# A change to a kernel

A Trainium2 kernel in Tile. Each change is traced through the code before it is run; then its result is given, and at the end why.

## The reference

~~~python
import jax, jax.numpy as jnp
from jax import lax
import numpy as np
D_MODEL = 1024
BATCH = 1
SEQ = 2048
DEPTH = 1
N_META = 16
ATT_HEADS = 16
HEAD_DIM = 64
ATT_WIDTH = ATT_HEADS * HEAD_DIM
POOL_WINDOWS = (2, 4, 8, 16)
POOL_GROUPS = len(POOL_WINDOWS)
POOL_WIDTH = D_MODEL
POOL_GROUP_WIDTH = POOL_WIDTH // POOL_GROUPS
MIX_WIDTH = ATT_WIDTH + POOL_WIDTH
Q_BLOCK = 128
LN_EPS = 1e-5
DEEPNORM_ALPHA = (2.0 * DEPTH) ** 0.25
DEEPNORM_BETA = (8.0 * DEPTH) ** -0.25
SPLITS = (ATT_WIDTH, 2 * ATT_WIDTH, 3 * ATT_WIDTH, 3 * ATT_WIDTH + ATT_HEADS,
          4 * ATT_WIDTH + ATT_HEADS, 4 * ATT_WIDTH + ATT_HEADS + POOL_WIDTH)
IN_COLS = 4 * ATT_WIDTH + ATT_HEADS + 2 * POOL_WIDTH
kernel_name = 'hybrid_fox_pool_deepnorm_layer'
def layer_norm(x, g, b):
    x32 = x.astype(jnp.float32)
    mu = jnp.mean(x32, axis=-1, keepdims=True)
    var = jnp.mean(jnp.square(x32 - mu), axis=-1, keepdims=True)
    y = (x32 - mu) * lax.rsqrt(var + LN_EPS) * g.astype(jnp.float32) + b.astype(jnp.float32)
    return y.astype(x.dtype)
def forgetting_attention(q, k, v, f_logit, b_forget):
    B, L, _ = q.shape
    q = q.reshape(B, L, ATT_HEADS, HEAD_DIM)
    k = k.reshape(B, L, ATT_HEADS, HEAD_DIM)
    v = v.reshape(B, L, ATT_HEADS, HEAD_DIM)
    log_f = jax.nn.log_sigmoid(f_logit.astype(jnp.float32) + b_forget.astype(jnp.float32))
    c = jnp.cumsum(log_f, axis=1)
    c_k = jnp.transpose(c, (0, 2, 1))
    key_pos = jnp.arange(L)
    scale = HEAD_DIM ** -0.5
    def attend(q_blk, c_blk, q_pos):
        s = jnp.einsum('bqhd,bkhd->bhqk', q_blk, k).astype(jnp.float32) * scale
        s = s + jnp.transpose(c_blk, (0, 2, 1))[..., :, None] - c_k[:, :, None, :]
        mask = key_pos[None, :] <= q_pos[:, None]
        s = jnp.where(mask[None, None], s, -jnp.inf)
        p = jax.nn.softmax(s, axis=-1).astype(v.dtype)
        return jnp.einsum('bhqk,bkhd->bqhd', p, v)
    o_meta = attend(q[:, :N_META], c[:, :N_META], jnp.arange(N_META))
    n_blk = (L - N_META) // Q_BLOCK
    q_blocks = jnp.moveaxis(q[:, N_META:].reshape(B, n_blk, Q_BLOCK, ATT_HEADS, HEAD_DIM), 1, 0)
    c_blocks = jnp.moveaxis(c[:, N_META:].reshape(B, n_blk, Q_BLOCK, ATT_HEADS), 1, 0)
    pos_blocks = (N_META + jnp.arange(n_blk * Q_BLOCK)).reshape(n_blk, Q_BLOCK)
    o_real = lax.map(lambda args: attend(*args), (q_blocks, c_blocks, pos_blocks))
    o_real = jnp.moveaxis(o_real, 0, 1).reshape(B, n_blk * Q_BLOCK, ATT_HEADS, HEAD_DIM)
    o = jnp.concatenate([o_meta, o_real], axis=1)
    return o.reshape(B, L, ATT_WIDTH)
def multiscale_pool(u, w_pool, pool_scale):
    B, L, _ = u.shape
    u32 = u.astype(jnp.float32)
    cs = jnp.pad(jnp.cumsum(u32, axis=1), ((0, 0), (1, 0), (0, 0)))
    t = jnp.arange(L)
    outs = []
    for gi, w in enumerate(POOL_WINDOWS):
        sl = slice(gi * POOL_GROUP_WIDTH, (gi + 1) * POOL_GROUP_WIDTH)
        csg = cs[:, :, sl]
        hi = csg[:, 1:]
        lo = jnp.pad(csg[:, :L + 1 - w], ((0, 0), (w - 1, 0), (0, 0)))
        cnt = jnp.minimum(t + 1, w).astype(jnp.float32)[None, :, None]
        outs.append((hi - lo) / cnt - u32[:, :, sl])
    d = jnp.stack(outs, axis=2)
    y = jnp.einsum('blgc,gce->blge', d, w_pool.astype(jnp.float32))
    y = y.reshape(B, L, POOL_WIDTH) * pool_scale.astype(jnp.float32)
    return y.astype(u.dtype)
def hybrid_layer(x, w_in, b_forget, w_pool, pool_scale, w_out, ln_g, ln_b):
    h = jnp.einsum('bld,dc->blc', x, w_in)
    q, k, v, f_logit, g_att, u, g_pool = jnp.split(h, SPLITS, axis=-1)
    a = forgetting_attention(q, k, v, f_logit, b_forget) * jax.nn.silu(g_att)
    p = multiscale_pool(u, w_pool, pool_scale) * jax.nn.silu(g_pool)
    y = jnp.einsum('blc,cd->bld', jnp.concatenate([a, p], axis=-1), w_out)
    return layer_norm(DEEPNORM_ALPHA * x + y, ln_g, ln_b)
def setup_inputs(seed: int = 0) -> dict:
    key = jax.random.key(seed)
    ks = jax.random.split(key, 13)
    f32 = jnp.float32
    x = jax.random.normal(ks[0], (BATCH, SEQ, D_MODEL), f32)
    meta_tokens = jax.random.normal(ks[1], (N_META, D_MODEL), f32)
    ln_in_g = 1.0 + 0.02 * jax.random.normal(ks[2], (D_MODEL,), f32)
    ln_in_b = 0.02 * jax.random.normal(ks[3], (D_MODEL,), f32)
    w_in = jax.random.normal(ks[4], (DEPTH, D_MODEL, IN_COLS), f32) * D_MODEL ** -0.5
    b_forget = (jnp.linspace(1.0, 6.0, ATT_HEADS, dtype=f32)[None, :]
                + 0.1 * jax.random.normal(ks[5], (DEPTH, ATT_HEADS), f32))
    w_pool = jax.random.normal(ks[6], (DEPTH, POOL_GROUPS, POOL_GROUP_WIDTH, POOL_GROUP_WIDTH), f32) * POOL_GROUP_WIDTH ** -0.5
    pool_scale = 1.0 + 0.1 * jax.random.normal(ks[7], (DEPTH, POOL_WIDTH), f32)
    w_out = jax.random.normal(ks[8], (DEPTH, MIX_WIDTH, D_MODEL), f32) * (MIX_WIDTH ** -0.5 * DEEPNORM_BETA)
    ln_g = 1.0 + 0.02 * jax.random.normal(ks[9], (DEPTH, D_MODEL), f32)
    ln_b = 0.02 * jax.random.normal(ks[10], (DEPTH, D_MODEL), f32)
    return {'x': x, 'meta_tokens': meta_tokens, 'ln_in_g': ln_in_g, 'ln_in_b': ln_in_b,
            'w_in': w_in, 'b_forget': b_forget, 'w_pool': w_pool, 'pool_scale': pool_scale,
            'w_out': w_out, 'ln_g': ln_g, 'ln_b': ln_b}
def reference(x, meta_tokens, ln_in_g, ln_in_b, w_in, b_forget, w_pool, pool_scale, w_out, ln_g, ln_b):
    B = x.shape[0]
    meta = jnp.broadcast_to(meta_tokens[None].astype(x.dtype), (B, N_META, D_MODEL))
    h = jnp.concatenate([meta, x], axis=1)
    h = layer_norm(h, ln_in_g, ln_in_b)
    for layer in range(DEPTH):
        h = hybrid_layer(h, w_in[layer], b_forget[layer], w_pool[layer], pool_scale[layer],
                         w_out[layer], ln_g[layer], ln_b[layer])
    return h[:, N_META:]
_drawn_inputs = setup_inputs
def setup_inputs(seed=0):
    import zlib
    import numpy as np
    out = dict(_drawn_inputs(seed))
    spreads = {}
    factors = {'meta_tokens': 8.0,
     'ln_in_g': 2.731,
     'ln_in_b': 2.931,
     'pool_scale': 3.182,
     'ln_g': 2.85,
     'ln_b': 2.921}
    for name, (base, spread) in spreads.items():
        noise = np.random.default_rng([zlib.crc32(name.encode()), seed]).standard_normal(out[name].shape)
        drawn = base * np.exp(spread * noise) if base else spread * noise
        out[name] = __import__('jax').numpy.asarray(drawn.astype(out[name].dtype))
    for name, factor in factors.items():
        out[name] = (out[name] * factor).astype(out[name].dtype)
    return out
~~~

## The kernel

This version passes the check below. Parts that the changes do not touch are left out, as marked.

~~~python
from collections import deque
from contextlib import ExitStack
import concourse.bass as bass
import concourse.tile as tile
from concourse import mybir
from concourse._compat import with_exitstack
from concourse.masks import make_identity
F32 = mybir.dt.float32
F32R = mybir.dt.float32r
BF16 = mybir.dt.bfloat16
AF = mybir.ActivationFunctionType
ALU = mybir.AluOpType
AX = mybir.AxisListType
P = 128
NM = 16
T = 2048
L = NM + T
D = 1024
KT = D // P
H = 16
DH = 64
NKT = 17
NEG = -1.0e30
EPS = 1e-5
ALPHA = 2.0 ** 0.25
WINDOWS = (2, 4, 8, 16)
CHUNKS = [(0, 416), (416, 828), (828, 1240), (1240, 1652), (1652, 2064)]
IN_ORDER = ("PE", "DVE", "Activation", "Pool")
DRAM = bass.MemoryType.DRAM
PSUM = bass.MemoryType.PSUM
def f32(ap):
    return ap.bitcast(F32)
# ... lines 33 to 53 left out
):
    nc = tc.nc
    last_on = {}
    def in_order(ins):
        raw = ins.ins
        e = str(raw.engine).split(".")[-1]
        if e in IN_ORDER:
            if e in last_on:
                tc.add_manual_dep(
                    raw, last_on[e].name,
                    mybir.DependencyInfo(mybir.DependencyClass.NoSync, mybir.DependencyReason.DATA),
                    reason="order",
                )
            last_on[e] = raw
        return ins
    class Ordered:
        def __init__(self, eng):
            self.eng = eng
        def __getattr__(self, name):
            f = getattr(self.eng, name)
            def call(*a, **k):
                return in_order(f(*a, **k))
            return call
# ... lines 77 to 85 left out
    def dma(out, in_):
        out, in_ = out[tuple(slice(None) for _ in out.shape)], in_[tuple(slice(None) for _ in in_.shape)]
        nc.sync.dma_start(
            out.bitcast(F32) if out.dtype == F32R else out, in_.bitcast(F32) if in_.dtype == F32R else in_
        )
    def mm3(ps, ah, al, bh, bl, first, last):
        mm(ps, ah, bh, start=first, stop=False)
        mm(ps, ah, bl, start=False, stop=False)
        mm(ps, al, bh, start=False, stop=last)
    def split(hi, lo, src, lo_eng=None):
        nc.scalar.copy(out=hi, in_=src)
        (lo_eng or nc.vector).tensor_tensor(out=lo, in0=src, in1=f32(hi), op=ALU.subtract)
    dram = ctx.enter_context(tc.tile_pool(name="dram", bufs=1, space=DRAM))
    def dtile(name, shape, dt):
        return dram.tile(shape, dt, tag=name, name=name)
# ... lines 101 to 118 left out
    def pool(stack, name, **k):
        if k.get("space") is not DRAM:
            k["reuse_waits"] = "tile"
        return stack.enter_context(tc.tile_pool(name=name, bufs=1, **k))
    cpool = pool(ctx, "cpool", side="right")
    ident = cpool.tile([P, P], F32, tag="ident", name="ident")
    make_identity(mk_ident, ident)
    identb = cpool.tile([P, P], BF16, tag="identb", name="identb")
    nc.vector.tensor_copy(identb, ident)
    mask_q = cpool.tile([P, P], BF16, tag="mask_q", name="mask_q")
# ... lines 129 to 133 left out
    mask_k = cpool.tile([P, P], BF16, tag="mask_k", name="mask_k")
# ... lines 135 to 139 left out
    mask_c = cpool.tile([P, NM], BF16, tag="mask_c", name="mask_c")
# ... lines 141 to 149 left out
    eps_t = cpool.tile([P, 1], F32, tag="eps_t", name="eps_t")
    nc.vector.memset(eps_t, EPS)
    bf_t = cpool.tile([H, 1], F32, tag="bf_t", name="bf_t")
    dma(bf_t, b_forget)
    psc_t = cpool.tile([P, 8], F32, tag="psc_t", name="psc_t")
    dma(psc_t, pool_scale)
    def bcast_row(dst, src):
        dma(dst, src[None, :].broadcast_to([P, D]))
    wfr = cpool.tile([P, KT, 48], F32R, tag="wfr", name="wfr")
# ... lines 159 to 161 left out
    hh = htp.tile([P, KT, L], F32R, tag="hh", name="hh")
    hl = htp.tile([P, KT, L], F32R, tag="hl", name="hl")
    psd = pool(phase_a, "psd", space=PSUM, side="right")
    def dense():
        return psd.tile([P, 512], F32, tag="d", name="d", bufs=2)
# ... lines 167 to 169 left out
    with ExitStack() as vscope:
# ... lines 171 to 173 left out
        def wslot(kind):
            if kind == "wst":
                return vpool.tile([P, 512], F32, tag="wst", name="wst", bufs=3)
            return vpool.tile([P, 512], F32R, tag=kind, name=kind, bufs=KT + 1)
        def vslot():
            return vpool.tile([P, 8 * P], F32R, tag="vs", name="vs", bufs=2)
        g_bc = lnp.tile([P, D], F32, tag="g_bc", name="g_bc")
        b_bc = lnp.tile([P, D], F32, tag="b_bc", name="b_bc")
        xts = {}
        def ln_load(i):
            n = NM if i < 0 else P
            xt = lnp.tile([P, D], F32, tag="xt", name="xt", bufs=4)
            dma(xt[:n], meta if i < 0 else x[P * i : P * (i + 1), :])
            xts[i] = xt
        def ln_norm(i):
            n = NM if i < 0 else P
            xt = xts[i]
            st = lnp.tile([P, 2, 6], F32, tag="bst", name="bst", bufs=2)
            for k in range(2):
                nc.vector.bn_stats(out=st[:n, k, :], in_=xt[:n, 512 * k : 512 * (k + 1)])
            mv = lnp.tile([P, 2], F32, tag="mv", name="mv", bufs=2)
            nc.vector.bn_aggr(out=mv[:n], in_=st[:n])
            rs = lnp.tile([P, 1], F32, tag="rs", name="rs", bufs=2)
            nc.scalar.activation(out=rs[:n], in_=mv[:n, 1:2], func=AF.Sqrt, bias=eps_t[:n])
            nc.vector.reciprocal(rs[:n], rs[:n])
            nb = lnp.tile([P, 1], F32, tag="nb", name="nb", bufs=2)
# ... lines 200 to 209 left out
        def ln_turn(i):
            n = NM if i < 0 else P
            xt = xts.pop(i)
            c0 = 0 if i < 0 else NM + P * i
            for q in range(2):
                tp = pst.tile([P, 4, P], F32, tag="tr", name="tr", bufs=2)
                for k in range(4):
                    nc.tensor.transpose(
                        tp[:, k, :n], xt[:n, P * (4 * q + k) : P * (4 * q + k + 1)], ident[:n, :n]
                    )
                dst = (slice(None), slice(4 * q, 4 * q + 4), slice(c0, c0 + n))
                split(hh[dst], hl[dst], tp[:, :, :n])
        def wv_load(half, kt):
            st = wslot("wst")
            dma(st, wv[half, kt])
            return st
        def wv_split(st):
            h_, l_ = wslot("wvh"), wslot("wvl")
            split(h_, l_, st)
            return h_, l_
# ... lines 230 to 242 left out
        def fuse_load(g, dh):
            us = []
            if dh == 0:
                us.append(wslot("wst"))
                dma(us[0].rearrange("p (k e) -> p k e", k=2), wpool[g])
            for k in range(2):
                us.append(wslot("wst"))
                dma(us[-1], wut[2 * g + k][:, 512 * dh : 512 * (dh + 1)])
            return us
        def fuse_split(us):
            r = []
            for u in us:
                h_, l_ = wslot("wvh"), wslot("wvl")
                split(h_, l_, u)
                r.append((h_, l_))
            return r
# ... lines 259 to 276 left out
        wfs = vpool.tile([P, KT, H], F32, tag="wfs", name="wfs")
# ... lines 278 to 334 left out
    def w_load(src):
        st = wq.tile([P, KT, P], F32, tag="wst", name="wst")
        dma(st, src)
        return st
    def w_slots():
        return [wq.tile([P, KT, P], F32R, tag=t, name=t, bufs=2) for t in ("wh", "wl")]
    def w_split(st):
        wh, wl = w_slots()
        split(wh, wl, st, nc.gpsimd)
        return wh, wl
    fp = pool(qscope, "fp")
    tri = fp.tile([P, 16, 8], F32, tag="tri", name="tri")
# ... lines 347 to 355 left out
    ones = fp.tile([P, 1], F32, tag="ones", name="ones")
    nc.vector.memset(ones, 1.0)
    for c0, c1 in CHUNKS:
# ... lines 359 to 363 left out
        zc = fp.tile([H, 416], F32, tag="zc", name="zc")
# ... lines 365 to 369 left out
    FW = L // 8
    zf = fp.tile([P, FW], F32, tag="zf", name="zf")
    dma(zf, fd.rearrange("h (s t) -> (h s) t", s=8))
    af = fp.tile([P, FW], F32, tag="af", name="af")
    uf = fp.tile([P, FW], F32, tag="uf", name="uf")
    lf = fp.tile([P, FW], F32, tag="lf", name="lf")
    off = fp.tile([P, 1], F32, tag="off", name="off")
# ... lines 377 to 396 left out
    def forget_end():
        tp = pst.tile([P, 4, P], F32, tag="tr", name="tr", bufs=2)
        mm(tp[:, 0, 0:1], tri.rearrange("p a b -> p (a b)"), zf[:, FW - 1 : FW], start=True, stop=True)
        nc.vector.tensor_copy(off, tp[:, 0, 0:1])
        nc.vector.tensor_scalar(
            out=zf, in0=zf, scalar1=off, scalar2=-1.0, op0=ALU.add, op1=ALU.mult
        )
        ch = fp.tile([P, FW], F32R, tag="af", name="ch")
        cl = fp.tile([P, FW], F32R, tag="uf", name="cl")
        split(ch, cl, zf)
        for t, d in ((0, ch), (1, cl)):
            dma(cd[t].rearrange("h (s t) -> (h s) t", s=8), d)
    ka = qp.tile([66, L], F32R, tag="ka", name="ka")
    qa = qp.tile([66, L], F32R, tag="qa", name="qa")
# ... lines 411 to 413 left out
    def tick():
        sched["steps"] -= 1
        if not pend:
            sched["credit"] = 0.0
            return
        sched["credit"] += max(0.3, len(pend) / max(sched["steps"], 1) if sched["tail"] else 0.0)
        while pend and sched["credit"] >= 1.0:
            sched["credit"] -= 1.0
            pend.popleft()()
    later = []
    def proj(w, c0, c1):
        ps = dense()
        for k in range(KT):
            mm3(
                ps[:, : c1 - c0], w[0][:, k], w[1][:, k], hh[:, k, c0:c1], hl[:, k, c0:c1],
                k == 0, k == KT - 1,
            )
            tick()
        if later:
            later.pop()()
        return ps[:, : c1 - c0]
    def max_piece(mx, i, p):
        lo, hi = max(112, 1024 * p), min(1024 * (p + 1), P * i + 256)
        base = 1024 * p
        def go():
            ps = psm.tile([P, 1024], F32, tag="mx", name="mx", bufs=2)
# ... lines 440 to 454 left out
    def max_end(h, mx):
        def go():
            nc.vector.tensor_tensor(
                out=mx[:, 0, 7:16], in0=mx[:, 0, 7:16], in1=mx[:, 1, 7:16], op=ALU.max
            )
            nc.vector.tensor_tensor(
                out=mx[:, 0, 15:16], in0=mx[:, 0, 15:16], in1=mx[:, 2, 15:16], op=ALU.max
            )
        def go2():
            tp = pst.tile([P, 4, P], F32, tag="tr", name="tr", bufs=2)
            nc.tensor.transpose(tp[:NM, 0, :], mx[:, 0, :], ident)
            mh = qp.tile([NM, P], F32R, tag="mh", name="mh")
            ml = qp.tile([NM, P], F32R, tag="ml", name="ml")
            nc.scalar.activation(out=mh, in_=tp[:NM, 0, :], func=AF.Copy, scale=-1.0)
            nc.vector.scalar_tensor_tensor(
                out=ml, in0=tp[:NM, 0, :], scalar=-1.0, in1=f32(mh),
                op0=ALU.mult, op1=ALU.subtract,
            )
            dma(md[h][0], mh)
            dma(md[h][1], ml)
        return [nothing, go, nothing, nothing, go2]
    def qk_job(h, w, mid):
        mx = qp.tile([P, 3, NM], F32, tag="mxs", name="mxs", bufs=2)
# ... lines 478 to 480 left out
        for ci, (c0, c1) in enumerate(CHUNKS):
# ... lines 482 to 487 left out
            lo = qp.tile([P, 416], F32R, tag="lo", name="lo", bufs=2)
# ... lines 489 to 510 left out
    def gp_job(c, w, mid):
        for j in range(4):
            ps = proj(w, NM + 512 * j, NM + 512 * (j + 1))
            if j == 0:
                sg = qp.tile([P, T], F32, tag="sg", name="sg")
            nc.scalar.activation(out=sg[:, 512 * j : 512 * (j + 1)], in_=ps, func=AF.Silu)
            if j == 1:
                mid()
        sg_cur[0] = sg
    def ga_job(c, w, mid):
        for j in range(4):
            ps = proj(w, NM + 512 * j, NM + 512 * (j + 1))
            st = wq.tile([P, 512], F32, tag="gst", name="gst", bufs=2)
            nc.scalar.activation(out=st, in_=ps, func=AF.Silu)
            dma(gd[c][:, 512 * j : 512 * (j + 1)], st)
            if j == 1:
                mid()
    def u_job(c, w, mid):
# ... lines 529 to 531 left out
        for ci, (c0, c1) in enumerate(CHUNKS):
            n = c1 - c0
            ps = proj(w, c0, c1)
            u = qp.tile([P, NM + 416], F32, tag="u", name="u", bufs=2)
# ... lines 536 to 539 left out
                nc.scalar.copy(out=u[:, 0:NM], in_=prev[:, prev_n : prev_n + NM])
            prev, prev_n = u, n
            s = u
            k = 1
            while k < win:
                first = first + k
                tag = "s" if 2 * k < win else "sl"
                nx = qp.tile([P, NM + 416], F32, tag=tag, name="s", bufs=2)
                nc.gpsimd.tensor_tensor(
                    out=nx[:, first : NM + n], in0=s[:, first : NM + n],
                    in1=s[:, first - k : NM + n - k], op=ALU.add,
                )
                s = nx
                k *= 2
            o0 = 2 * NM if c0 == 0 else NM
            t0 = c0 + o0 - NM - NM
            m = NM + n - o0
            def finish(s=s, u=u, n=n, o0=o0, t0=t0, m=m):
                nc.vector.scalar_tensor_tensor(
                    out=s[:, o0 : NM + n], in0=s[:, o0 : NM + n], scalar=1.0 / win,
                    in1=u[:, o0 : NM + n], op0=ALU.mult, op1=ALU.subtract,
                )
                nc.vector.scalar_tensor_tensor(
                    out=s[:, o0 : NM + n], in0=s[:, o0 : NM + n], scalar=psc_t[:, c : c + 1],
                    in1=sg[:, t0 : t0 + m], op0=ALU.mult, op1=ALU.mult,
                )
                ph = qp.tile([P, 416], F32R, tag="ph", name="ph", bufs=2)
                pl = qp.tile([P, 416], F32R, tag="pl", name="pl", bufs=2)
                split(ph[:, :m], pl[:, :m], s[:, o0 : NM + n], nc.gpsimd)
                dma(xmix["p", "h"][c, :, t0 : t0 + m], ph[:, :m])
                dma(xmix["p", "l"][c, :, t0 : t0 + m], pl[:, :m])
            later.append(finish)
            if ci == 1:
                mid()
    others = []
    for c in range(8):
        others.append((gp_job, c, wgp[c]))
        others.append((u_job, c, None))
    for c in range(8):
        others.append((ga_job, c, wga[c]))
    jobs = [others.pop(0), others.pop(0)]
    for h in range(H):
        jobs.append((qk_job, h, wqk[h]))
        while len(others) > 3 and 24 - len(others) < 2 + (h + 1) * 19 // 15:
            jobs.append(others.pop(0))
    jobs += others
    last_qk = max(n for n, j in enumerate(jobs) if j[0] is qk_job)
    sched["tail"] = False
    def fetch(n):
        if n < len(jobs) and jobs[n][2] is not None:
            return w_load(jobs[n][2])
        return None
    def ready(n, st):
        if st is not None:
            return w_split(st)
        w = w_slots()
        for t in range(2):
            dma(w[t], wupd[jobs[n][1]][t])
        return w
    cur = ready(0, fetch(0))
    state = {"st": fetch(1)}
    def nothing():
        pass
    pend.extend([nothing] * 3 + [forget_chain] + [nothing] * 5 + [forget_end])
    def run_jobs(n0, n1):
        for n in range(n0, n1):
            fn, a, _ = jobs[n]
            def mid():
                if n + 1 < len(jobs):
                    state["w"] = ready(n + 1, state["st"])
                    state["st"] = fetch(n + 2)
            w = state.get("w") or cur
            if fn is not qk_job:
                m = n
                steps = 0
                while m < len(jobs) and jobs[m][0] is not qk_job:
                    steps += 40 if jobs[m][0] is u_job else 32
                    m += 1
                sched["steps"] = steps + KT
                sched["tail"] = True
            fn(a, w, mid)
    run_jobs(0, last_qk + 2)
    while pend:
        pend.popleft()()
    qscope.close()
    scope_t.close()
    scope_m.close()
    phase_b = ExitStack()
    kvs = [pool(phase_b, "kv0"), None]
    pss = pool(phase_b, "pss", space=PSUM)
    kas, kbs, vts = [], [], []
    def kv_set(pl, s):
        ka = pl.tile([68, L], F32R, tag=f"ka{s}", name="ka")
        kb = pl.tile([P, L], F32R, tag=f"kb{s}", name="kb")
        vt = pl.tile([P, NKT - 1, P + 2], F32R, tag=f"vt{s}", name="vt")
        vc = pl.tile([P, 4, P + 2], F32R, tag=f"vc{s}", name="vc")
        nc.gpsimd.memset(f32(ka[0:2, :]), 1.0)
        nc.gpsimd.memset(f32(vc[96:P]), 0.0)
        for v in (vt, vc):
            nc.gpsimd.memset(f32(v[:, :, P : P + 2]), 1.0)
        kas.append(ka)
        kbs.append(kb)
        vts.append((vt, vc))
    kv_set(kvs[0], 0)
    zo = kvs[0].tile([P, DH + 2], F32R, tag="zo", name="zo")
    nc.vector.memset(f32(zo[:, 0:DH]), 0.0)
    nc.vector.memset(f32(zo[:, DH:]), 1.0)
    NQ = 3
    qas = []
    for s in range(NQ):
        qa = kvs[0].tile([68, 512], F32R, tag=f"qa{s}", name="qa")
        nc.vector.memset(f32(qa[0:4, :]), 1.0)
        qas.append(qa)
    loaded = {h: 0 for h in range(H)}
    def load_kv(h, i):
        ka, kb, (vt, vc) = kas[h % 2], kbs[h % 2], vts[h % 2]
        half, h8 = divmod(h, 8)
        if i == loaded[h]:
            loaded[h] += 1
            c0, c1 = 512 * i + (NM if i else 0), 512 * (i + 1) + NM
            dma(ka[2:4, c0:c1], cd[:, h, c0:c1])
            dma(ka[4:68, c0:c1], khd[h][:, c0:c1])
            dma(kb[0:DH, c0:c1], khd[h][:, c0:c1])
            dma(kb[DH:P, c0:c1], lod[h][DH:P, c0:c1])
            dma(vt[:, 4 * i : 4 * i + 4, 0:P], vd[half][h8, :, 4 * i : 4 * i + 4, :])
            dma(vc[P - NM : P, i, 0:P], vd[half][h8, :NM, 4 * i + 4, :])
    seqn = [(h, j) for h in range(H - 2) for j in range(4)]
    seqn += [(h, j) for j in range(3, -1, -1) for h in (H - 2, H - 1)]
    NB = len(seqn)
    qt = {}
    def load_q(n):
        h, j = seqn[n]
        qa = qas[n % NQ]
        qb = kvs[0].tile([P, 512], F32R, tag="qb", name="qb", bufs=NQ)
        sl = slice(NM + 512 * j, NM + 512 * (j + 1))
        dma(qa[0:2, :], md[h][:, 4 * j : 4 * j + 4, :].rearrange("a t q -> a (t q)"))
        dma(qa[4:68, :], qhd[h][:, sl])
        dma(qb[0:DH, :], lod[h][0:DH, sl])
        dma(qb[DH:P, :], qhd[h][:, sl])
        qt[n] = (qa, qb)
    last_use = {h: max(n for n, t in enumerate(seqn) if t[0] == h) for h in range(H)}
    first_use = {h: min(n for n, t in enumerate(seqn) if t[0] == h) for h in range(H)}
    kvq = deque()
    for n, (h, j) in enumerate(seqn):
        kvq.extend((h, i) for i in range(4) if i <= j and (h, i) not in kvq)
    fetched = [0]
    def prefetch(n, nv):
        k = 0
        while kvq:
            h, i = kvq[0]
            near = any(t[0] == h and t[1] >= i for t in seqn[n : n + 2])
            if h >= 2 and last_use[h - 2] >= nv or (k and not near) or first_use[h] > n + 5:
                break
            load_kv(h, i)
            kvq.popleft()
            k += 1
        while fetched[0] < min(NB, n + 3):
            load_q(fetched[0])
            fetched[0] += 1
    load_kv(0, 0)
    load_q(0)
    fetched[0] = 1
    kvq.popleft()
    run_jobs(last_qk + 2, len(jobs))
    phase_a.close()
    phase_w = ExitStack()
    bw = pool(phase_w, "bw", side="right")
    gt = pool(phase_w, "gt", side="right")
    psd1 = pool(phase_b, "psd1", space=PSUM)
    pso = pool(phase_b, "pso", space=PSUM)
    bp = pool(phase_b, "bp")
    kv_set(bp, 1)
    wsl = {}
    def wo_load(pl, half, n, k):
        st = pl.tile([P, 512], F32, tag="wst", name="wst", bufs=4)
        dma(st, wout[8 * half + k, :, 512 * n : 512 * (n + 1)])
        return st
    def wo_split(pl, half, n, k, st, eng=None):
        wh = pl.tile([P, 512], F32R, tag="wh", name="wh", bufs=KT)
        wl = pl.tile([P, 512], F32R, tag="wl", name="wl", bufs=KT)
        split(wh, wl, st, eng)
        wsl[half, n, k] = (wh, wl)
    def load_x(pl, half, tt, bufs=2):
        xs = []
        for part in "hl":
            t = pl.tile([P, 8, P], F32R, tag="x" + part, name="x" + part, bufs=bufs)
            dma(t, xmix[half, part][:, :, P * tt : P * (tt + 1)].rearrange("c p t -> p c t"))
            xs.append(t)
        return xs
    def wo_task(args):
        def a():
            st = wo_load(bw, *args)
            todo_late.append((state["round"] + 2, lambda: wo_split(bw, *args, st, nc.gpsimd)))
        return a
    wtasks = deque(wo_task((1, 0, k)) for k in range(KT))
    todo_late = deque()
    def out_tiles(half, n, tiles, base, scale, after_w):
        nxt = load_x(bw, "ap"[half], tiles[0])
        while (half, n, KT - 1) not in wsl:
            yield 0
        yield 0
        yield 0
        for i, tt in enumerate(tiles):
            xs = nxt
            if i + 1 < len(tiles):
                nxt = load_x(bw, "ap"[half], tiles[i + 1])
            ht = bw.tile([P, 512], F32, tag="ht", name="ht", bufs=2)
            sl = (slice(P * tt, P * (tt + 1)), slice(512 * n, 512 * (n + 1)))
            dma(ht, base[sl])
            ps = psd1.tile([P, 512], F32, tag="d", name="d", bufs=1)
            for k in range(KT):
                wh, wl = wsl[half, n, k]
                for t, (a, b) in enumerate(((0, wh), (0, wl), (1, wh))):
                    last = k == KT - 1 and t == 2
                    mm(ps, xs[a][:, k], b, start=k == 0 and t == 0, stop=last)
                    if t == 2 and i + 1 == len(tiles) and after_w:
                        wtasks.append(wo_task((*after_w, k)))
                    if not last:
                        yield 1
            yt = bw.tile([P, 512], F32, tag="yt", name="yt", bufs=2)
            nc.vector.scalar_tensor_tensor(
                out=yt, in0=ht, scalar=scale, in1=ps, op0=ALU.mult, op1=ALU.add
            )
            dma(yd[sl], yt)
            yield 2
    EARLY = [12, 13, 14, 15]
    order = [4 * j + i for j in range(2, -1, -1) for i in range(4)] + EARLY
    first_x = []
    def out_proj():
        yield from out_tiles(1, 0, range(16), hd, ALPHA, (1, 1))
        yield from out_tiles(1, 1, range(16), hd, ALPHA, (0, 0))
        while (KT - 1, 3) not in gated:
            yield 0
        yield from out_tiles(0, 0, EARLY, yd, 1.0, None)
        for tt in order[:2]:
            while (KT - 1, tt // 4) not in gated:
                yield 0
            first_x.append(load_x(bw, "a", tt))
    filler = out_proj()
    filled = [0]
    def fill(n, force=False):
        while n > 0:
            r = next(filler, None)
            if not r:
                return
            filled[0] += 1
            n -= 1
            if r == 2 and not force:
                return
    def units(j):
        full = [(kt, 0, 512) for kt in range(4 * j)]
        us = [full[a : a + 2] for a in range(0, 4 * j, 2)]
        us.append([(4 * j, 0, 512), (4 * j + 1, 112, 400)])
        us.append([(4 * j + 2, 240, 272), (4 * j + 3, 368, 144), (4 * j + 4, 496, 16)])
        return us
    araw = {}
    gated = set()
    post = []
    def after(d, fn):
        state["id"] = state.get("id", 0) + 1
        post.append((state["round"] + d, state["id"], fn))
    def chunk_end(p, j):
        sl = slice(512 * j, 512 * (j + 1))
        st = gt.tile([P, 8], F32, tag="st", name="st", bufs=2)
        dma(st, sd[p][:, sl].rearrange("a (b c) -> a b c", c=8))
        def s1():
            nc.vector.reciprocal(st, st)
            dma(rd[p][:, sl].rearrange("a (b c) -> a b c", c=8), st)
            rb = gt.tile([P, 512], F32, tag="rb", name="rb", bufs=2)
            for e in range(2):
                dma(rb[DH * e : DH * (e + 1), :], rd[p][e : e + 1, sl].broadcast_to([DH, 512]))
            sg = gt.tile([P, 512], F32, tag="sg", name="sg", bufs=2)
            dma(sg, gd[p][:, sl])
            def s2():
                a = araw.pop((p, j))
                for t in (rb, sg):
                    nc.gpsimd.tensor_tensor(out=a, in0=a, in1=t, op=ALU.mult)
                def s3():
                    ah = gt.tile([P, 512], F32R, tag="ah", name="ah", bufs=2)
                    al = gt.tile([P, 512], F32R, tag="al", name="al", bufs=2)
                    nc.vector.tensor_copy(out=ah, in_=a)
                    nc.gpsimd.tensor_tensor(out=al, in0=a, in1=f32(ah), op=ALU.subtract)
                    dma(xmix["a", "h"][p, :, sl], ah)
                    dma(xmix["a", "l"][p, :, sl], al)
                    gated.add((p, j))
                after(2, s3)
            after(4, s2)
        after(5, s1)
    seq = []
    for n, (h, j) in enumerate(seqn):
        us = units(j)
        for i, u in enumerate(us):
            seq.append((n, i, u, len(us)))
    units_state = {}
    units_tu = {}
    accs = {}
    def emit_s(m):
        n, i, u, nu = seq[m]
        h, j = seqn[n]
        qa, qb = qt[n]
        ka, kb = kas[h % 2], kbs[h % 2]
        ps = pss.tile([P, 1024], F32, tag="s", name="s", bufs=2)
        off = 0
        places = []
        for kt, q0, w in u:
            o = ps[:, off : off + w]
            ks = slice(P * kt, P * (kt + 1))
            if w == NM:
                ks = slice(P * kt - P + NM, P * kt + NM)
            diag = kt >= 4 * j
            places.append((kt, q0, w, off))
            off += w
            mm(o, ka[:, ks], qa[:, q0:512], start=True, stop=False)
            mm(o, kb[:, ks], qb[:, q0:512], start=False, stop=not diag)
            if diag:
                m0 = 16 if kt == 4 * j else 0
                mw = min(P, m0 + w) - m0
                mask = mask_c if w == NM else mask_k[:, m0 : m0 + mw]
                mm(o[:, 0:mw], identb, mask, start=False, stop=True)
        ph = bp.tile([P, 1024], F32R, tag="ph", name="ph", bufs=3)
        pl = bp.tile([P, 1024], F32R, tag="pl", name="pl", bufs=3)
        nc.scalar.activation(out=ph[:, :off], in_=ps[:, :off], func=AF.Exp)
        nc.scalar.activation(out=ps[:, :off], in_=ps[:, :off], func=AF.Exp)
        units_state[m] = (ph, pl, places)
        late_pl[m] = (ps, ph, pl, off)
        if i < 2 * j:
            if i == 0:
                accs[n] = bp.tile([P, 512], F32, tag="acc", name="acc", bufs=2)
                tu = accs[n]
            else:
                tu = bp.tile([P, 512], F32, tag="tu", name="tu", bufs=3)
            nc.gpsimd.tensor_tensor(
                out=tu, in0=f32(ph[:, 0:512]), in1=f32(ph[:, 512:1024]), op=ALU.add
            )
            units_tu[m] = tu
    def emit_pl(m):
        n, i, u, nu = seq[m]
        h, j = seqn[n]
        if 3 <= i <= 2 * j + 1:
            nc.vector.tensor_tensor(out=accs[n], in0=accs[n], in1=units_tu.pop(m - 2), op=ALU.add)
            if i == 2 * j + 1:
                th = bp.tile([P, 512], F32R, tag="th", name="th")
                tl = bp.tile([P, 512], F32R, tag="tl", name="tl")
                nc.vector.tensor_copy(out=th, in_=accs[n])
                nc.vector.tensor_tensor(out=tl, in0=accs[n], in1=f32(th), op=ALU.subtract)
                accs[n] = (th, tl)
        ps, ph, pl, off = late_pl.pop(m)
        nc.vector.tensor_tensor(
            out=pl[:, :off], in0=ps[:, :off], in1=f32(ph[:, :off]), op=ALU.subtract
        )
    late_pl = {}
    xy = {}
    def emit_pv(m):
        n, i, u, nu = seq[m]
        h, j = seqn[n]
        vt, vc = vts[h % 2]
        ph, pl, places = units_state.pop(m)
        if i == 0:
            xy[0] = pso.tile([P, 512], F32, tag="x", name="xo", bufs=2)
            xy[1] = pso.tile([P, 512], F32, tag="y", name="yo", bufs=1)
        xo, yo = xy[0], xy[1]
        last_u = i == nu - 1
        np_ = len(places)
        full = i < 2 * j
        for idx, (kt, q0, w, off) in enumerate(places):
            first = i == 0 and idx == 0
            sl = slice(off, off + w)
            rows, v = (slice(96, P), vc[:, j]) if w == NM else (slice(0, P), vt[:, kt])
            mm(
                xo[:, q0:512], v[rows, 0:P], ph[rows, sl],
                start=first, stop=last_u and idx == np_ - 1,
            )
            if not full:
                mm(yo[0 : DH + 2, q0:512], zo[rows], ph[rows, sl], start=first, stop=False)
        if last_u and j:
            for t in accs.pop(n):
                mm(yo[0 : DH + 2, :], zo, t, start=False, stop=False)
        for idx, (kt, q0, w, off) in enumerate(places):
            rows, v = (slice(96, P), vc[:, j]) if w == NM else (slice(0, P), vt[:, kt])
            mm(
                yo[0 : DH + 2, q0:512], v[rows, DH:], pl[rows, off : off + w],
                start=full and i == 0 and idx == 0, stop=last_u and idx == np_ - 1,
            )
        if last_u:
            c1 = bp.tile([65, 512], F32, tag="c1", name="c1", bufs=2)
            nc.scalar.copy(out=c1, in_=yo[0:65, :])
            t = bp.tile([DH, 512], F32, tag="t", name="t", bufs=2)
            nc.vector.tensor_tensor(out=t, in0=xo[DH:P, :], in1=c1[0:DH, :], op=ALU.add)
            p, e = divmod(h, 2)
            if e == 0:
                araw[p, j] = gt.tile([P, 512], F32, tag="araw", name="araw", bufs=6)
            sl = slice(512 * j, 512 * (j + 1))
            nc.vector.tensor_tensor(
                out=araw[p, j][DH * e : DH * (e + 1), :], in0=xo[0:DH, :], in1=t, op=ALU.add
            )
            dma(sd[p][e : e + 1, sl], c1[64:65, :])
            if e == 1:
                after(1, lambda: chunk_end(p, j))
    total_fill = 2 * 16 * KT * 3
    nseq = len(seq)
    def service():
        state["round"] += 1
        r = state["round"]
        while todo_late and todo_late[0][0] <= r:
            todo_late.popleft()[1]()
        if wtasks:
            wtasks.popleft()()
        due = sorted(t for t in post if t[0] <= r)
        for t in due:
            post.remove(t)
            t[2]()
    state["round"] = 0
    state["fill"] = 0.0
    def weight(m):
        n, i, u, nu = seq[m] if m < nseq else seq[-1]
        return 2.0 if i < nu - 2 else 1.0
    LEAD, TAIL = 12, 24
    for m in range(nseq + 2):
        if m < nseq:
            emit_s(m)
        if m >= LEAD:
            if m < nseq - TAIL:
                w = [weight(t) for t in range(m, nseq - TAIL)]
                state["fill"] += (total_fill - filled[0]) * w[0] / sum(w)
            else:
                state["fill"] = 8.0
            k = min(int(state["fill"]), 8)
            state["fill"] = min(state["fill"] - k, 4.0)
            fill(k)
        if m < nseq:
            emit_pl(m)
        if m > 1:
            emit_pv(m - 2)
        if 0 < m < nseq:
            prefetch(seq[m][0], seq[m - 1][0])
        service()
    fill(2 * total_fill, True)
    phase_b.close()
    phase_c = ExitStack()
    psc = pool(phase_c, "psc", space=PSUM)
    cp = pool(phase_c, "cp")
    g_bc = cp.tile([P, D], F32, tag="g_bc", name="g_bc")
    b_bc = cp.tile([P, D], F32, tag="b_bc", name="b_bc")
    def c_load(tt):
        xs = first_x.pop(0) if first_x else load_x(cp, "a", tt, 5)
        yt = cp.tile([P, D], F32, tag="yt", name="yt", bufs=6)
        dma(yt, yd[P * tt : P * (tt + 1), :])
        st = cp.tile([P, 2, 6], F32, tag="bst", name="bst", bufs=6)
        return xs, yt, st
    def c_half(tt, xs, yt, st, n):
        nsl = slice(512 * n, 512 * (n + 1))
        if n or tt not in EARLY:
            ps = psc.tile([P, 512], F32, tag="d", name="d", bufs=4)
            for k in range(KT):
                wh, wl = wsl[0, n, k]
                mm3(ps, xs[0][:, k], xs[1][:, k], wh, wl, k == 0, k == KT - 1)
            nc.vector.tensor_tensor(out=yt[:, nsl], in0=ps, in1=yt[:, nsl], op=ALU.add)
        nc.vector.bn_stats(out=st[:, n, :], in_=yt[:, nsl])
    AHEAD = 3
    WAHEAD = 4
    tiles = [c_load(order[i]) for i in range(2)]
    sts = [wo_load(bw, 0, 1, k) for k in range(WAHEAD)]
    tiles += [c_load(order[i]) for i in range(2, AHEAD + 1)]
    for i in range(AHEAD):
        c_half(order[i], *tiles[i], 0)
        for k in range(KT * i // AHEAD, KT * (i + 1) // AHEAD):
            wo_split(cp, 0, 1, k, sts[k])
            if k + WAHEAD < KT:
                sts.append(wo_load(bw, 0, 1, k + WAHEAD))
            service()
    while post:
        service()
    bcast_row(g_bc, ln_g)
    bcast_row(b_bc, ln_b)
    for i, tt in enumerate(order):
        if i + AHEAD < 16:
            c_half(order[i + AHEAD], *tiles[i + AHEAD], 0)
        if i + AHEAD + 1 < 16:
            tiles.append(c_load(order[i + AHEAD + 1]))
        xs, yt, st = tiles[i]
        c_half(tt, xs, yt, st, 1)
        mv = cp.tile([P, 2], F32, tag="mv", name="mv", bufs=2)
        nc.vector.bn_aggr(out=mv, in_=st)
        rs = cp.tile([P, 1], F32, tag="rs", name="rs", bufs=2)
        nc.scalar.activation(out=rs, in_=mv[:, 1:2], func=AF.Sqrt, bias=eps_t)
        nc.vector.reciprocal(rs, rs)
        nc.vector.tensor_scalar(
            out=yt, in0=yt, scalar1=mv[:, 0:1], scalar2=rs, op0=ALU.subtract, op1=ALU.mult
        )
        last = i >= 14
        for q in range(2 if last else 1):
            qs = slice(512 * q, 512 * (q + 1)) if last else slice(0, D)
            eng = nc.vector if last else nc.gpsimd
            eng.tensor_tensor(out=yt[:, qs], in0=yt[:, qs], in1=g_bc[:, qs], op=ALU.mult)
            eng.tensor_tensor(out=yt[:, qs], in0=yt[:, qs], in1=b_bc[:, qs], op=ALU.add)
            dma(out[P * tt : P * (tt + 1), qs], yt[:, qs])
    phase_c.close()
    phase_w.close()
def _layout(inputs):
    import numpy as np
    a = {k: np.asarray(v) for k, v in inputs.items()}
    w = a["w_in"][0]
    def cols(lo, n):
        return w[:, lo : lo + n]
    def col_tiles(m):
        return m.reshape(KT, P, 8, P).transpose(2, 1, 0, 3)
    q = cols(0, D).reshape(KT, P, H, 1, DH)
    k = cols(D, D).reshape(KT, P, H, 1, DH)
    qk = np.concatenate([q, k], axis=3).transpose(2, 1, 0, 3, 4).reshape(H, P, KT, P)
    g0 = 3 * D + H
    arrays = {
        "x": a["x"].reshape(T, D),
        "meta": a["meta_tokens"],
        "ln_in_g": a["ln_in_g"],
        "ln_in_b": a["ln_in_b"],
        "wqk": qk,
        "wv": cols(2 * D, D).reshape(KT, P, 2, 512).transpose(2, 0, 1, 3),
        "wf": cols(3 * D, H).reshape(KT, P, H).transpose(1, 0, 2),
        "wga": col_tiles(cols(g0, D)),
        "wgp": col_tiles(cols(g0 + 2 * D, D)),
        "wut": cols(g0 + D, D).T.reshape(KT, P, D),
        "wpool": a["w_pool"][0].reshape(4, 2, P, 256).transpose(0, 2, 1, 3),
        "wout": a["w_out"][0].reshape(16, P, D),
        "b_forget": a["b_forget"].reshape(H, 1),
        "pool_scale": a["pool_scale"].reshape(8, P).T,
        "ln_g": a["ln_g"].reshape(D),
        "ln_b": a["ln_b"].reshape(D),
    }
    return {k: np.ascontiguousarray(v) for k, v in arrays.items()}
def kernel(**inputs):
    import concourse.bacc as _bacc
    import concourse.tile as _tile
    from concourse import mybir as _mybir
    from concourse.bass_utils import run_bass_kernel_spmd as _run
    nc = _bacc.Bacc("TRN2", target_bir_lowering=False, num_devices=1)
    arrays, args = {}, []
    for name, arr in _layout(inputs).items():
        arrays[f"in_{name}_dram"] = arr
        args.append(
            nc.dram_tensor(
                f"in_{name}_dram", arr.shape, _mybir.dt.from_np(arr.dtype), kind="ExternalInput"
            ).ap()
        )
    args.append(nc.dram_tensor("out_0_dram", (T, D), F32, kind="ExternalOutput").ap())
    with _tile.TileContext(nc) as tc:
        kernel_body(tc, *args)
    r = _run(nc, [arrays], core_ids=[0])
    return r.results[0]["out_0_dram"].reshape(1, T, D)
~~~

## The check

Each version is built for the chip and then run in the instruction-level simulator with its race detector on. The run must end, and the outputs must be finite and agree with the reference within bounds. A version can fail by a data race, a semaphore race, a deadlock, NaN or inf, wrong values, a read of memory that it has not written, or a refusal by the build. The simulator fills memory that was never written with NaN and refuses most reads of bytes that still belong to an earlier tile. Tile gives a tile its slot at its first write; tiles of one tag take their slots in the order in which the code first writes them, while other ready work may be reordered; a deadlock over slots is found when the kernel is built.

## Change 1, to the kernel above

~~~diff
--- before.py
+++ after.py
@@ -737,8 +737,8 @@
         nxt = load_x(bw, "ap"[half], tiles[0])
         while (half, n, KT - 1) not in wsl:
             yield 0
-        yield 0
-        yield 0
+        for _ in range(3):
+            yield 0
         for i, tt in enumerate(tiles):
             xs = nxt
             if i + 1 < len(tiles):
@@ -995,20 +995,22 @@
                 mm3(ps, xs[0][:, k], xs[1][:, k], wh, wl, k == 0, k == KT - 1)
             nc.vector.tensor_tensor(out=yt[:, nsl], in0=ps, in1=yt[:, nsl], op=ALU.add)
         nc.vector.bn_stats(out=st[:, n, :], in_=yt[:, nsl])
-    AHEAD = 3
+    AHEAD = 4
     WAHEAD = 4
     tiles = [c_load(order[i]) for i in range(2)]
     sts = [wo_load(bw, 0, 1, k) for k in range(WAHEAD)]
-    tiles += [c_load(order[i]) for i in range(2, AHEAD + 1)]
-    for i in range(AHEAD):
+    tiles += [c_load(order[i]) for i in range(2, AHEAD)]
+    for i in range(AHEAD - 1):
         c_half(order[i], *tiles[i], 0)
-        for k in range(KT * i // AHEAD, KT * (i + 1) // AHEAD):
+        for k in range(KT * i // (AHEAD - 1), KT * (i + 1) // (AHEAD - 1)):
             wo_split(cp, 0, 1, k, sts[k])
             if k + WAHEAD < KT:
                 sts.append(wo_load(bw, 0, 1, k + WAHEAD))
             service()
     while post:
         service()
+    tiles.append(c_load(order[AHEAD]))
+    c_half(order[AHEAD - 1], *tiles[AHEAD - 1], 0)
     bcast_row(g_bc, ln_g)
     bcast_row(b_bc, ln_b)
     for i, tt in enumerate(order):
~~~

### Trace

1. The diff, hunk by hunk.
 - `out_tiles`: two `yield 0` before the tile loop become three. It touches when fill steps run, hence `wsl`, `wtasks`, `gated`, `first_x`, the `psd1` bank and bw tags "xh", "xl", "ht", "yt".
 - `AHEAD` goes 3 to 4. It touches cp tags "xh", "xl" (bufs=5), "yt" and "bst" (bufs=6), psc "d" (bufs=4).
 - The preload range becomes `range(2, AHEAD)`, and the preliminary loop runs `AHEAD - 1` trips with the same divisor.
 - After `while post`, `c_load(order[4])` and `c_half(order[3], ..., 0)` are added.

2. Preload counts. Before: `range(2, 4)`, so tiles 0 to 3. After: `range(2, 4)` again. The first loop has three trips in both versions. The k ranges are 0-1, 2-4, 5-7, so all eight `wo_split(cp, 0, 1, k, ...)` still run, with `sts` reaching k=7 in time: trip 0 appends 4 and 5, trip 1 appends 6 and 7. Nothing changes here.

3. List indices. At the main loop `tiles` holds 0 to 4. Trip 0 halves index 4 and appends 5; trip 11 halves 15 (11+4) and skips its append, since 11+5 is not below 16. Trip 10 appends 15. Half 0 runs on 0-2, then 3, then 4-15: each tile once, before its half 1 and before `bn_aggr`.

4. Does the new `c_load(order[4])` read `xmix` before it is written? `order[4]` is 4, in chunk j=1. Head 15's j=1 and j=0 chunks finish late, but the load follows `while post: service()`, and s1, s2, s3 are all entries of `post`, so every `dma(xmix["a", ...])` has been emitted. Chunk 3 and chunk 2 tiles are considered in step 6.

5. Does the extra zero lose fill steps? `fill` returns on any falsy value, and the final `fill(2 * total_fill, True)` is one call, so a zero met there would cut off EARLY work silently. The count is needed. `total_fill` is 768 = 32 tiles x 24 yields (23 ones and a 2). Units per head are 2+4+6+8 = 20, so N = 320. The last 24 units are heads 14 and 15 at j=2,1,0 (6+6+4+4+2+2). The last unit of (15,3) is N-25, its `emit_pv` comes at m = N-23, and `chunk_end` runs in that round's service. Then +5, +4, +2 put s3 at m = N-12. From m = N-11 `(7,3)` is in `gated`.

6. Are half 1's 768 steps done by then? The spread recomputes from `filled[0]`, so zeros are made up; the average is under 3 per round, and the last round before N-24 adds the whole remainder, with 8 per round after. The two extra zero calls therefore shift little. The (0,0) weights are pushed during the last (1,1) tile at about one a round, popped one per service, and split two rounds later: near N-20, ahead of N-11. Zeros in EARLY's head fall at N-11, N-10, N-9. Steps start at N-8; ten rounds to N+1 give 80 of 96 steps (88 before). The forced call does the remaining 16 without meeting a zero. It then tests `(7, 2)`: last unit N-13, `emit_pv` N-11, s3 at N. So both `first_x` loads go out, and tiles 10 and 11 also read a finished chunk. The suspicion closes with margin: even several more zeros would have fitted.

7. cp "xh"/"xl" with five slots. Tiles 0 and 1 come from bw. At trip i, loads reach i+5. At i=2 tiles 2 to 7 are six loads for five slots, while tile 2's `c_half(..., 1)` is emitted after tile 7's load. Is that a deadlock? Tile 7's load needs the release of tile 2, which needs the half-1 matmuls of tile 2. Those matmuls follow `c_half(order[6], ..., 0)` on PE; tile 6 is the fifth load and has a free slot. They need the cp "wh"/"wl" weights and a psc bank, none of which depends on tile 7. `IN_ORDER` chains each engine only to itself, so the load, on the SP queue, can be scheduled after them. Tile 7's reader is `c_half(order[7], ..., 0)` at trip 3, behind tile 2's half 1 on PE. There is no cycle; the load is only late.

8. The general case and the last. Tile i+5's load waits for PE of trip i, its first use is trip i+1. At i=10, tile 15 waits for tile 10's half 1. EARLY tiles use no PSUM at half 0 but read xs at half 1. First-write order within each tag remains the code order.

9. "yt", six slots. At trip i tiles i to i+5 are live, exactly six. Tile i+5 takes tile i-1's slot, freed by its output DMA emitted in trip i-1. That DMA waits on Pool or DVE work of trip i-1, none of it dependent on tile i+5. For trip 1, tile 6 needs tile 0's slot, whose output is already emitted. It closes with no slot spare.

10. "bst" is first written by `bn_stats` at half 0: live i to i+4, five of six. psc "d": each bank is freed by the DVE add directly after its matmul group. DVE order i+4 half 0, then i half 1, matches PE order.

11. The added `c_half(order[3], ..., 0)` uses `wsl[0, 0, k]` from bw, still open, and never overwritten since (0,1) splits go to cp. `order[3]` is 11, not EARLY, so it adds the full product to `yd` data, whose chunk was stored in the (1,*) passes. Its neighbours are c_half(2) before and c_half(4) after. Tile sizes and bufs are unchanged, so space is the same. `bcast_row` still precedes the first use of `g_bc`.

12. Weighing. The riskiest new access is the sixth "xh"/"xl" load in five slots; it closes because tile i's half 1 never depends on tile i+5. The extra zero leaves the forced fill free of zeros. No fault is found, so a pass is expected, with residual doubt over slot handling in the scheduler.

Verdict before the run: it passes the check (chance of passing: 88 in 100).

### Result

The version passed the check.

## Why change 1 passed

A near version produced NaN or inf:

~~~text
NonfiniteError: xah_133 has 16384 nan elements, 12.5%
~~~

From that version to this one:

~~~diff
--- before.py
+++ after.py
@@ -996,12 +996,12 @@
             nc.vector.tensor_tensor(out=yt[:, nsl], in0=ps, in1=yt[:, nsl], op=ALU.add)
         nc.vector.bn_stats(out=st[:, n, :], in_=yt[:, nsl])
-    AHEAD = 3
+    AHEAD = 4
     WAHEAD = 4
     tiles = [c_load(order[i]) for i in range(2)]
     sts = [wo_load(bw, 0, 1, k) for k in range(WAHEAD)]
-    tiles += [c_load(order[i]) for i in range(2, AHEAD + 2)]
-    for i in range(AHEAD):
+    tiles += [c_load(order[i]) for i in range(2, AHEAD)]
+    for i in range(AHEAD - 1):
         c_half(order[i], *tiles[i], 0)
-        for k in range(KT * i // AHEAD, KT * (i + 1) // AHEAD):
+        for k in range(KT * i // (AHEAD - 1), KT * (i + 1) // (AHEAD - 1)):
             wo_split(cp, 0, 1, k, sts[k])
             if k + WAHEAD < KT:
@@ -1010,4 +1010,6 @@
     while post:
         service()
+    tiles.append(c_load(order[AHEAD]))
+    c_half(order[AHEAD - 1], *tiles[AHEAD - 1], 0)
     bcast_row(g_bc, ln_g)
     bcast_row(b_bc, ln_b)
@@ -1015,8 +1017,8 @@
         if i + AHEAD < 16:
             c_half(order[i + AHEAD], *tiles[i + AHEAD], 0)
+        if i + AHEAD + 1 < 16:
+            tiles.append(c_load(order[i + AHEAD + 1]))
         xs, yt, st = tiles[i]
         c_half(tt, xs, yt, st, 1)
-        if i + AHEAD + 2 < 16:
-            tiles.append(c_load(order[i + AHEAD + 2]))
         mv = cp.tile([P, 2], F32, tag="mv", name="mv", bufs=2)
         nc.vector.bn_aggr(out=mv, in_=st)
~~~

The easiest place to break is the moment at which `order[4]` is loaded. It is tile 4, columns 512 to 639, in chunk j=1. Head 15's last j=1 unit is N-5 of N=320, its `emit_pv` falls in iteration N-3, and the delays 1, 5, 4, 2 put s3, which stores `xmix["a", "h"][p, :, sl]` for p=7, at iteration N+8. The main loop ends at N+1, so seven later `service()` calls are needed.

The near version preloaded `range(2, AHEAD + 2)` with AHEAD=3, indices 2, 3 and 4, before any of those calls. Its read of tile 4 came ahead of the p=7 store. A tile read is 8 x 128 x 128 = 131072 elements. One missing p is 128 x 128 = 16384, exactly the 12.5% of the message. That `xah` is the DRAM tensor behind `xmix["a", "h"]` is likely, since its naming line is not printed.

This version preloads `range(2, AHEAD)`, indices 2 and 3 (tiles 10 and 11, whose p=7 store falls at N), and puts `tiles.append(c_load(order[AHEAD]))` after `while post: service()`. The rule comes from the code and the check's NaN fill: a load emitted before its store gets no dependency on it. On a chip it would read stale bytes (not run).

The trace in hindsight. The forecast was right. Step 4 decided it, with step 2's count of the preload: the `order[4]` load follows the drained `post`. Step 6's s3 at N for `(7, 2)` recounts correctly and covers tiles 10 and 11. Step 8 is false in "Tile i+5's load waits for PE of trip i": at trips 0 and 1, indices 5 and 6 take the fourth and fifth free cp slots, and the wait begins at i=2. Step 12 ranks the sixth load in five slots as riskiest; the near run shows that the load's place before the drain is the sharper edge, though step 4 had closed it. The pass settles the doubt over slot handling, for the build. It also agrees with the fill count of step 6 (80 of 96 steps, then 16 forced).

To carry over. When a change deepens or moves a prefetch from DRAM that deferred callbacks fill, work out the round in which the last store for that tile is emitted and check that the load comes after it in the code.
